# A change to a kernel

A Trainium2 kernel in raw Bass. Each change is traced through the code before it is run; then its result is given, and at the end why.

## The inputs

From the reference program:

~~~python
D_MODEL = 1024
BATCH = 1
SEQ = 256
DEPTH = 1
GRID_W = 64
MEM_LEN = 256
MEM_HEADS = 4
MEM_HEAD_DIM = 128
HEAD_DIM = 64
NA_HEADS = 8
NA_WIN_ROWS = 8
NA_WIN_COLS = 16
DIL_GROUPS = ((128, 1), (512, 4), (2048, 16))
DIL_HEADS_PER_GROUP = 4
DIL_HEADS = DIL_HEADS_PER_GROUP * len(DIL_GROUPS)
DIL_BLOCK = 128
T5_BUCKETS = 32
T5_MAX_DIST = 1024
N_EXPERTS = 32
TOP_K = 4
D_FF = D_MODEL
SWIGLU_ALPHA = 1.702
SWIGLU_LIMIT = 7.0
MOE_BLOCK = 128
RMS_EPS = 1e-6
NEG_INF = -1e30
N_BRANCH = 3
WIDTH_A = NA_HEADS * HEAD_DIM
WIDTH_B = DIL_HEADS * HEAD_DIM
WIDTH_B_OUT = DIL_HEADS_PER_GROUP * HEAD_DIM
WIDTH_C = MEM_HEADS * MEM_HEAD_DIM
IN_COLS = 3 * WIDTH_A + 3 * WIDTH_B + WIDTH_C + N_BRANCH * D_MODEL
kernel_name = "hybrid_gated_na_dilated_mem_moe_encoder"
_drawn_inputs = setup_inputs
def setup_inputs(seed: int = 0) -> dict:
    key = jax.random.key(seed)
    ks = jax.random.split(key, 24)
    f32 = jnp.float32
    nrm = lambda k, shape, s: jax.random.normal(k, shape, f32) * s
    L = DEPTH
    return {
        "x": nrm(ks[0], (BATCH, SEQ, D_MODEL), 1.0),
        "mem": nrm(ks[1], (BATCH, MEM_LEN, D_MODEL), 1.0),
        "attn_norm_g": 1.0 + nrm(ks[2], (L, D_MODEL), 0.02),
        "mem_norm_g": 1.0 + nrm(ks[3], (L, D_MODEL), 0.02),
        "w_in": nrm(ks[4], (L, D_MODEL, IN_COLS), D_MODEL ** -0.5),
        "w_mem_kv": nrm(ks[5], (L, D_MODEL, 2 * WIDTH_C), D_MODEL ** -0.5),
        "na_rpb": nrm(ks[6], (L, NA_HEADS, 2 * NA_WIN_ROWS - 1, 2 * NA_WIN_COLS - 1), 0.2),
        "t5_rel_bias": nrm(ks[7], (T5_BUCKETS, DIL_HEADS), 0.2),
        "w_branch_a": nrm(ks[8], (L, WIDTH_A, D_MODEL), WIDTH_A ** -0.5),
        "w_branch_b": nrm(ks[9], (L, WIDTH_B_OUT, D_MODEL), WIDTH_B_OUT ** -0.5),
        "w_branch_c": nrm(ks[10], (L, WIDTH_C, D_MODEL), WIDTH_C ** -0.5),
        "w_out": nrm(ks[11], (L, D_MODEL, D_MODEL), D_MODEL ** -0.5),
        "ffn_norm_g": 1.0 + nrm(ks[12], (L, D_MODEL), 0.02),
        "router_w": nrm(ks[13], (L, D_MODEL, N_EXPERTS), D_MODEL ** -0.5),
        "router_b": nrm(ks[14], (L, N_EXPERTS), 0.01),
        "expert_w_gate_up": nrm(ks[15], (L, N_EXPERTS, D_MODEL, 2 * D_FF), D_MODEL ** -0.5),
        "expert_b_gate_up": nrm(ks[16], (L, N_EXPERTS, 2 * D_FF), 0.02),
        "expert_w_down": nrm(ks[17], (L, N_EXPERTS, D_FF, D_MODEL), D_FF ** -0.5),
        "expert_b_down": nrm(ks[18], (L, N_EXPERTS, D_MODEL), 0.02),
        "final_norm_g": 1.0 + nrm(ks[19], (D_MODEL,), 0.02),
    }
def setup_inputs(seed=0):
    import zlib
    import numpy as np
    out = dict(_drawn_inputs(seed))
    spreads = {}
    factors = {'mem_norm_g': 5.021,
     'expert_b_gate_up': 5.124,
     'expert_b_down': 5.932,
     'final_norm_g': 8.055,
     'na_rpb': 2.867,
     't5_rel_bias': 6.426,
     'router_b': 3.416}
    for name, (base, spread) in spreads.items():
        noise = np.random.default_rng([zlib.crc32(name.encode()), seed]).standard_normal(out[name].shape)
        drawn = base * np.exp(spread * noise) if base else spread * noise
        out[name] = __import__('jax').numpy.asarray(drawn.astype(out[name].dtype))
    for name, factor in factors.items():
        out[name] = (out[name] * factor).astype(out[name].dtype)
    return out
~~~

## The kernel

This version passes the check below. Parts that the changes do not touch are left out, as marked.

~~~python
import math
from contextlib import ExitStack
import numpy as np
import concourse.bass as bass
from concourse import mybir
F32 = mybir.dt.float32
F32R = mybir.dt.float32r
I32 = mybir.dt.int32
ALU = mybir.AluOpType
ACT = mybir.ActivationFunctionType
AX_X = mybir.AxisListType.X
P = 128
D = 1024
KC = D // P
S = 256
T = S // P
MEM = 256
GRID_W, WIN_COLS, WIN_ROWS = 64, 16, 8
# ... lines 19 to 25 left out
EXPERTS, TOP_K = 32, 4
# ... lines 27 to 31 left out
BLK = 64
CHUNK = 2048
RING = 20
ARENA = 47600
# ... lines 36 to 42 stand in the diff
REL = 2 * S
IMG = 2 * P + 2
SLOTS_W = 256
FRONT = ([("mem", i) for i in range(4)] + [("in", i) for i in (15, 16)] + [("in", i) for i in range(15)]
         + [("in", i) for i in range(17, 21)]
         + [("branch_a", 0), ("in", 25), ("in", 26), ("branch_a", 1), ("in", 27), ("branch_c", 0), ("in", 28),
            ("branch_c", 1), ("in", 21), ("branch_b", 0), ("in", 22), ("in", 23), ("in", 24)]
# ... lines 50 to 55 stand in the diff
WIDE_LAST = [i + 1 for i in WIDE_FIRST]
# ... lines 57 to 62 stand in the diff
LAST_OF_B = (8, 11)
# ... lines 64 to 69 left out
STEP_SLOT = {s: i for i, s in STEP_AFTER.items()}
# ... lines 71 to 77 stand in the diff
QK_DONE, QKV_DONE = {"C": 6, "A": 10, "B": 18}, {"C": 6, "A": 12, "B": 21}
QKT = {0: 8, 1: 10, 2: 12, 3: 14, 6: 16, 7: 18, 8: 20, 9: 22, 10: 0, 11: 2, 15: 4, 16: 6}
# ... lines 80 to 85 left out
    kind, _, g = UNITS[u]
    return kind == "B" and g > 0
def image_rows(u):
    kind, j, g = UNITS[u]
    return 2 * j if kind == "A" else NA_HEADS + g * GROUP_HEADS + 2 * j
def unit_blocks(u):
    kind, j, g = UNITS[u]
# ... lines 93 to 96 left out
PART_PAIRS = ((0, 0), (1, 0), (0, 1))
def output_blocks(o):
    kind, j, _ = UNITS[last_unit_of(o)]
# ... lines 100 to 103 left out
    return gate_up_chunk(n + 1) + KC if n + 1 < EXPERTS else EXPERT_CHUNKS * EXPERTS - 4
# ... lines 105 to 111 stand in the diff
        order += [(n, *t) for t in (lent if n == LENT_TO else long if FIRST_LONG <= n < EXPERTS - 1 else short)]
        order += [(n - 1, *t) for t in (first_down if n == 1 else down if n < EXPERTS - 1 else end_down)]
# ... lines 114 to 122 left out
def build(nc, t):
    w_in = t["w_in"].rearrange("l (k p) c -> (l p) k c", p=P)
    w_mem = t["w_mem_kv"].rearrange("l (k p) c -> (l p) k c", p=P)
    w_out = t["w_out"].rearrange("l (k p) c -> (l p) k c", p=P)
# ... lines 127 to 132 left out
    with ExitStack() as ctx:
        def sb(name, shape, dt=F32):
            return ctx.enter_context(nc.sbuf_tensor(name, shape, dt))
        def sem(name):
            return ctx.enter_context(nc.semaphore(name))
        ident = sb("ident", [P, P])
        g_rows = sb("g_rows", [4 * KC, P])
        g_cols = sb("g_cols", [P, 4 * KC])
        eps = sb("eps", [P, 1])
        x = sb("x_tokens", [P, T, D])
        xn = sb("x_normed", [P, T, D])
        hHL = sb("h_T_parts", [P, 2, KC, S], F32R)
        h_at = nc.sbuf_base - 2 * KC * S * 4
        until_ranked = sb("until_ranked", [P, 512])
        rw = until_ranked[:, 0:KC * EXPERTS].rearrange("p (k e) -> p k e", k=KC)
        earlier, ones = until_ranked[:, 256:256 + P], until_ranked[:, 256 + P:512]
# ... lines 149 to 156 left out
        MOE0 = RING * CHUNK
        arena = nc.alloc_sbuf_tensor_at("arena", [P, ARENA], F32, offset=base)
        ring = arena[:, 0:RING * CHUNK].rearrange("p (r c) -> p r c", r=RING)
        def split_at(name, at, *dims):
            return nc.alloc_sbuf_tensor_at(name, [P, *dims], F32R, offset=base + 4 * at)
        def area(off, *dims):
            n = int(np.prod(dims))
            assert off + n <= ARENA
            flat = arena[:, off:off + n]
            if len(dims) == 2:
                return flat.rearrange("p (a b) -> p a b", a=dims[0])
            if len(dims) == 3:
                return flat.rearrange("p (a b c) -> p a b c", a=dims[0], b=dims[1])
            if len(dims) == 4:
                return flat.rearrange("p (a b c d) -> p a b c d", a=dims[0], b=dims[1], c=dims[2])
            return flat
# ... lines 173 to 175 left out
        v_at, qk_at = stats_at + 256, QK_SLOT * CHUNK
# ... lines 177 to 189 left out
        mem_n = area(GATE_SLOT * CHUNK, T, D)
        t5_rows = area(GATE_SLOT * CHUNK, REL)[0:DIL_HEADS, :]
# ... lines 192 to 208 stand in the diff
            half = v[:, :, 0:512] if lo >= 512 else mv
            return half[:, :, lo % 512:lo % 512 + width]
# ... lines 211 to 213 left out
        place = [MOE0]
        def moe(*dims):
# ... lines 216 to 228 stand in the diff
        wT_sel = moe(S)[0:EXPERTS, :]
        pick = split_at("pick", place[0], 2, 2 * BLK)
# ... lines 231 to 235 left out
        tmp_a, tmp_b, count = moe(T, EXPERTS), moe(T, EXPERTS), moe(EXPERTS)
        w_sel, keys = moe(T, EXPERTS), moe(T, EXPERTS + 4)
# ... lines 238 to 243 stand in the diff
        final = xn[:]
        ps = ctx.enter_context(nc.psum_tensor("ps", [P, 8, 512], F32))
        landed = [sem(f"landed{i}") for i in range(RING)]
        lent_in = {c: sem(f"lent_in{c}") for c in LENT}
        sums_open, overflow_added = sem("sums_open"), sem("overflow_added")
        first_in, t5_in_done, consts_in = sem("first_in"), sem("t5_in_done"), sem("consts_in")
# ... lines 250 to 257 left out
        chunk_used = sem("chunk_used")
        gcols_ps, gcols_ok = sem("gcols_ps"), sem("gcols_ok")
        t5_ps, t5_copied = sem("t5_ps"), sem("t5_copied")
        rstd_ready, x1T_act, x1T_dve, parts_ps, parts_in, square_parts = (
            sem("rstd_ready"), sem("x1T_act"), sem("x1T_dve"), sem("parts_ps"), sem("parts_in"), sem("square_parts"))
        x1_turned = sem("x1_turned")
        high_ready, low_ready = sem("high_ready"), sem("low_ready")
        normed, tile_normed = sem("normed"), sem("tile_normed")
        ones_ready, first_half_in = sem("ones_ready"), sem("first_half_in")
        turned = sem("turned")
        h_high, h_low = sem("h_high"), sem("h_low")
        sums_ready = sem("sums_ready")
# ... lines 270 to 275 stand in the diff
        pv_done, out_high, out_low = sem("pv_done"), sem("out_high"), sem("out_low")
# ... lines 277 to 288 left out
        dve_chain = sem("dve_chain")
# ... lines 290 to 300 stand in the diff
                       LENT[0]: [bias_flat[:, 0:512], bias_flat[:, 512:1024], until_ranked[:], until_routed],
# ... lines 302 to 313 left out
        def bcast(ap, axis, n):
            dims = [list(d) for d in ap.ap]
            return bass.AP(ap.tensor, ap.offset, dims[:axis] + [[0, n]] + dims[axis:])
# ... lines 317 to 329 left out
        def _(sp):
            def load_weights(e, j, m, r):
# ... lines 332 to 336 left out
                sp.dma_start(ring[:, r:r + m, :].rearrange("p r c -> p (r c)"), src).then_inc(landed[r], 16)
            def lend(c, first, n, place):
                e, j, _ = TRANSFERS[c]
                src = w_gu[bass.ds(e, 1), :, j * CHUNK + 512 * first:j * CHUNK + 512 * (first + n)].rearrange("o p c -> (o p) c")
                sp.dma_start(place, src).then_inc(lent_in[c], 16)
            for tt in range(T):
                sp.dma_start(mem_raw[:, tt, :], t["mem"].rearrange("b (t p) d -> (b p) t d", p=P)[:, tt, :]).then_inc(mem_in[tt], 16)
            sp.dma_start(ident[:], t["ident"]).then_inc(first_in, 16)
            sp.dma_start(g_rows[:], t["g_rows"]).then_inc(first_in, 16)
            for i in range(NF):
                if i == 1:
                    sp.dma_start(x[:], t["x"].rearrange("b (p t) d -> (b p) t d", p=P)).then_inc(x_in, 16)
# ... lines 349 to 355 stand in the diff
                if i in WIDE_FIRST or i in WIDE_LAST:
                    late = int(i in WIDE_LAST)
# ... lines 358 to 365 stand in the diff
                else:
                    src, dst = w_br[kind][:, :, n * 512:(n + 1) * 512], dst.rearrange("p (k c) -> p k c", k=4)
# ... lines 368 to 374 stand in the diff
                    if c == MEM_V_SLOT:
                        sp.wait_ge(branch_evac, 4)
                    if c == QK_SLOT:
                        sp.wait_ge(chunk_used, ONLY_B + 1)
# ... lines 379 to 381 left out
                if i == FRONT_RING - 1:
                    sp.dma_start(na_mask[:], t["na_mask"]).then_inc(consts_in, 16)
                    sp.dma_start(earlier, t["earlier"]).then_inc(consts_in, 16)
                    sp.dma_start(stack4[:], t["stack4"]).then_inc(consts_in, 16)
# ... lines 386 to 401 left out
            def load_bias():
                for part in range(2):
                    for h in range(2):
                        row = EXPERTS * (2 * part + h)
                        sp.dma_start(bias_raw[row:row + EXPERTS], b_gu[0].rearrange("e (b h c) -> h e b c", b=2, h=2)[h]
                                     ).then_inc(bias_in, 16)
# ... lines 408 to 416 stand in the diff
# ... lines 417 to 421 left out
            for c, (_, _, m) in TRANSFERS.items():
                if c < RING or c in LENT:
                    continue
                sp.wait_ge(chunk_used, NF + c - RING + m)
# ... lines 426 to 435 left out
            with sp.If(0 < n_over):
                sp.dma_start(far_iota, bass.AP(t["iota"].tensor, 0, [[0, P], [1, D]])).then_inc(iota_in, 16)
                with sp.Fori(0, MAX_OVERFLOW) as b:
                    with sp.If(b < n_over):
                        e_b = sp.value_load(ovf[0:1, bass.ds(b, 1)], min_val=0, max_val=EXPERTS - 1)
                        sp.wait_ge(chunk_used, b * EXPERT_CHUNKS + (NF + ALL_CHUNKS))
# ... lines 442 to 448 left out
        def _(pool):
            for i in range(NF):
                if i:
# ... lines 452 to 458 stand in the diff
            pool.wait_ge(rstd_ready, 1)
            nc.gpsimd.tensor_scalar(by_row(xn, 0), rows_of(x, 0), rstd[:, 2, 0:1], None, ALU.mult).then_inc(normed, 1)
        @block.tensor
        def _(pe):
            def mm(out, lhsT, rhs, start, stop, **kw):
                return nc.tensor.matmul(out, lhsT, rhs, start=start, stop=stop, **kw)
            def turn(src, m, first_bank):
                pe.wait_ge(normed, m + 1)
                for k in range(KC):
                    for tt in range(T):
                        last = nc.tensor.transpose(ps[:, first_bank + k // 2, (k % 2) * S + tt * P:(k % 2) * S + (tt + 1) * P],
                                                   src[:, tt, k * P:(k + 1) * P], ident[:])
                    if k % 2:
                        last.then_inc(turned, 1)
            pe.wait_ge(ones_ready, 1)
# ... lines 474 to 481 stand in the diff
                if u:
                    pe.wait_ge(scores_drained, u)
                else:
                    pe.wait_ge(h_low, 8)
# ... lines 486 to 516 left out
            def attend(u):
# ... lines 518 to 541 left out
                if kind == "C":
                    for hh in range(2):
                        for kt in range(T):
                            h = 2 * j + hh
# ... lines 546 to 562 stand in the diff
                    pe.wait_ge(high_ready, 2 * i + 1 + k // (kc // 2))
                if a == 2 and k == 0:
                    pe.wait_ge(low_ready, i + 1)
            def turn_merged(q):
                pe.wait_ge(merged_ready, q + 1)
                for k in range(2):
                    for tt in range(T):
# ... lines 570 to 607 stand in the diff
                w = [part.rearrange("p (k c) -> p k c", k=4) for part in (high_of(i), low_of(i))]
                bank = PLAIN[i - late] % 2
                for tt in range(T):
                    if not late and tt == 1 and i:
                        pe.wait_ge(front_evac, PLAIN[i])
                    for a, (ha, wa) in enumerate(PART_PAIRS):
                        for k in range(4):
                            if tt == 0:
                                parts_of_chunk(i, a, k, 4)
                            last = mm(ps[:, (bank + tt) % 2, :], h[:, ha, 4 * late + k, tt * P:(tt + 1) * P], w[wa][:, k, :],
                                      not late and a == 0 and k == 0, late == 1 and a == 2 and k == 3)
                    if late and tt == 0:
# ... lines 620 to 629 stand in the diff
                    pe.wait_ge(t5_in_done, 48)
                    mm(ps[0:DIL_HEADS, 7, :], t5_in[:], onehot[:], True, True).then_inc(t5_ps, 1)
                if kind.startswith("branch"):
                    pe.wait_ge(scores_drained, NU)
                    if i - PLAIN[i]:
                        pe.wait_ge(branch_evac, i - PLAIN[i])
                    pe.wait_ge(out_low, {"branch_a": 6, "branch_c": 2, "branch_b": 8}[kind])
                    outs = {"branch_a": (2, 3, 4, 5), "branch_c": (0, 1), "branch_b": (6, 7)}[kind]
                    high = [b + a for b, n_blocks in map(output_blocks, outs) for a in range(n_blocks)]
# ... lines 639 to 651 left out
                    last.then_inc(chunk_used, 1)
                elif i in WIDE_FIRST or i in WIDE_LAST:
                    if i in WIDE_FIRST:
# ... lines 655 to 669 stand in the diff
# ... lines 670 to 672 left out
                    if 0 <= s - PV_LAG < NU:
# ... lines 674 to 684 stand in the diff
                cols = slice(256 * half, 256 * half + 256)
                mm(ps[:, 7, cols], ident[:], x[:, 1, 512 + 256 * half:768 + 256 * half], half == 0, False, skip_group_check=True)
            open_half_with_x(0)
            pe.wait_ge(parts_in, 1)
# ... lines 689 to 857 left out
        def _(act):
# ... lines 859 to 867 left out
# ... lines 868 to 880 stand in the diff
                    act.wait_ge(chunk_used, i - 1)
                for h in range(2):
                    half = slice(h * CHUNK // 2, (h + 1) * CHUNK // 2)
                    nc.scalar.copy(high_of(i)[:, half], raw_of(i)[:, half]).then_inc(high_ready, 1)
            act.wait_ge(eps_ready, 1)
# ... lines 886 to 892 stand in the diff
            high_part(1)
            def exps(u):
# ... lines 895 to 897 left out
                for hh in range(2):
                    for tt in range(T):
                        p = scores[:, u % 4, hh, tt, 0:P if own_parity(u) else S]
                        last = nc.scalar.activation(p, p, ACT.Exp, bias=neg_max[:, o, 2 * hh + tt:2 * hh + tt + 1],
                                                    accum_out=exp_sum[:, u, 2 * hh + tt:2 * hh + tt + 1])
# ... lines 903 to 911 left out
            def move_wide(i, tt):
# ... lines 913 to 922 left out
                e.then_inc(front_evac, 1)
            for i, (kind, n) in enumerate(FRONT):
                if i == 1:
                    high_of_turned(hHL, 1, 1, range(4, 8))
                if i in WIDE_LAST:
                    act.wait_ge(wide_done, WIDE_LAST.index(i) + 1)
                    move_wide(i, 0)
# ... lines 930 to 936 stand in the diff
                if i in WIDE_LAST:
                    act.wait_ge(chunk_used, i + 1)
                    move_wide(i, 1)
                elif kind in ("mem", "in") and i not in WIDE_FIRST:
                    act.wait_ge(chunk_used, i + 1)
# ... lines 942 to 961 left out
# ... lines 962 to 971 stand in the diff
                    u = s - TURN_LAG
                    if 0 <= u < NU:
# ... lines 974 to 977 left out
                        nc.scalar.copy(pT[:, u % 2, 1, 0:k], ps[:, 7, 0:k * S].rearrange("p (k q) -> p k q", k=k)).then_inc(pT_act, 1)
# ... lines 979 to 983 left out
                    if 0 <= u < NU and u == last_unit_of(OUTPUT_OF[u]):
                        o = OUTPUT_OF[u]
# ... lines 986 to 1005 stand in the diff
            nc.scalar.mul(by_row(xn, 1), rows_of(x, 1), rstd[:, 2, 1:2]).then_inc(tile_normed, 1)
            act.wait_ge(top_ready, 1)
            for tt in range(T):
# ... lines 1009 to 1011 left out
            nc.scalar.copy(bias_parts[:], bias_raw[:]).then_inc(bias_high, 1)
# ... lines 1013 to 1065 left out
        def _(dve):
# ... lines 1067 to 1078 left out
            def low_of_turned(parts, turn_no, gain, banks, first=0):
                for q, bank in enumerate(banks, first):
# ... lines 1081 to 1094 stand in the diff
                    return vec.tensor_tensor(m, g, y, ALU.mult)
                link(vec.tensor_tensor(g, g, y, ALU.mult))
                return vec.tensor_tensor(m, m, g, ALU.add)
            vec.memset(eps[:], EPS).then_inc(eps_ready, 1)
# ... lines 1099 to 1105 stand in the diff
                else:
                    dve.wait_ge(first_half_in, 16)
# ... lines 1108 to 1114 stand in the diff
            vec.tensor_copy(t5_rows, ps[0:DIL_HEADS, 7, :]).then_inc(t5_copied, 1)
            for i, (kind, n) in enumerate(FRONT):
                if kind in ("branch_a", "branch_c"):
                    dve.wait_ge(chunk_used, i + 1)
                    dve.wait_ge(front_evac, PLAIN[i])
                    merge(ps[:, 2:4, :], int(kind != "branch_c"), 512 * n, 512, kind == "branch_c").then_inc(branch_evac, 1)
                if ONLY_B <= i < OUT0:
                    q = i - ONLY_B
                    dve.wait_ge(chunk_used, ONLY_B + 1)
                    dve.wait_ge(front_evac, PLAIN[i + 1])
                    b = 2 + 2 * (q // 2)
# ... lines 1126 to 1146 stand in the diff
                    s = STEP_AFTER[i]
                    if s < NU:
# ... lines 1149 to 1155 left out
                        for tt in range(T):
                            src = ps[:, 2:4, tt * S:(tt + 1) * S]
                            dst = src if kind_u == "A" else scores[:, s % 4, :, tt, :]
# ... lines 1159 to 1204 left out
                    if 0 <= u < NU and u == last_unit_of(OUTPUT_OF[u]):
                        dve.wait_ge(out_high, OUTPUT_OF[u] + 1)
                        high, low, src = output_parts(OUTPUT_OF[u])
                        vec.tensor_tensor(low, src, high.bitcast(F32), ALU.subtract).then_inc(out_low, 1)
            link(vec.memset(logits[:, :, EXPERTS:], SENTINEL))
            link(vec.memset(keys[:, :, EXPERTS:], -NO_SLOT))
            vec.memset(b_tmp[:], 0.0).then_inc(gu_drained, 1)
# ... lines 1212 to 1218 stand in the diff
                link(vec.scalar_tensor_tensor(logits[:, tt, 0:EXPERTS], ps[:, 0, 128 + tt * EXPERTS:128 + (tt + 1) * EXPERTS],
                                              rstd[:, 2, tt:tt + 1], rb[:], ALU.mult, ALU.add))
            for tt in range(T):
                link(vec.max(top8[:, tt, :], logits[:, tt, :]))
            vec.tensor_scalar(neg_top, top8[:, :, 0], -1.0, None, ALU.mult).then_inc(top_ready, 1)
# ... lines 1224 to 1332 left out
    half = T5_BUCKETS // 2
# ... lines 1334 to 1348 left out
    col = np.arange(GRID_W)
# ... lines 1350 to 1383 left out
~~~

## The check

Each version is built for the chip and then run in the instruction-level simulator with its race detector on. The run must end, and the outputs must be finite and agree with the reference within bounds. A version can fail by a data race, a semaphore race, a deadlock, NaN or inf, wrong values, a read of memory that it has not written, or a refusal by the build. The simulator fills memory that was never written with NaN and refuses most reads of bytes that still belong to an earlier tile. The race detector takes semaphore waits and drains, with what follows from them, as order. Queue order serves between TensorE's matmuls and transposes, except in the row-tile case below; on another engine it does not order a compute instruction's write after an earlier compute instruction's read, whatever the distance. It also counts as data races, when nothing orders them, two engines on one PSUM bank and 32-partition quadrant, reads included; two matmuls from different row tiles of one tiling mode into one bank and quadrant; and two Pool instructions in which different Q7 cores both read or both write the same 16 partitions, the cores being counted from each operand's start partition. A wait on an engine's compute instruction covers its earlier compute instructions. Most reads of SBUF or PSUM bytes last written under another tensor's name are refused, padding included.

## Change 1, to the kernel above

~~~diff
--- before.py
+++ after.py
@@ -36,7 +36,7 @@
 MEM_V_SLOT, SCORE_SLOT, GATE_SLOT, QK_SLOT = 7, 8, 10, 17
 FRONT_SLOT, FRONT_RING = 12, 4
 HIGH_SLOTS = (11, 16)
-LATE_HIGHS = {40: 0, 41: 1}
+LATE = {40: 1, 41: 0}
 IMAGES = 3
 EXPERT_CHUNKS = 12
 MAX_OVERFLOW = S * TOP_K // BLK
@@ -50,6 +50,7 @@
          + [("out", i) for i in range(4)])
 NF = len(FRONT)
 OUT0 = NF - 4
+assert tuple(LATE) == (NF - 2, NF - 1)
 LAST_A, ONLY_B = FRONT.index(("branch_a", 1)), FRONT.index(("branch_b", 0))
 WIDE = (("mem", 2), ("in", 4), ("in", 12), ("in", 17), ("in", 19), ("in", 25))
 WIDE_FIRST = [i for i, chunk in enumerate(FRONT) if chunk in WIDE]
@@ -57,6 +58,7 @@
 assert all(FRONT[i + 1] == (FRONT[i][0], FRONT[i][1] + 1) for i in WIDE_FIRST)
 PLAIN = [sum(not kind.startswith("branch") for kind, _ in FRONT[:i]) for i in range(NF + 1)]
 MERGE_BANK = (6, 7, 2, 3)
+OUT_BANK = ((PLAIN[OUT0] % 2, (PLAIN[OUT0] + 1) % 2), (6, 7))
 UNITS = [("C", 0, 0), ("C", 1, 0)] + [("A", j, 0) for j in range(4)] + [("B", j, g) for j in range(2) for g in range(3)]
 NU = len(UNITS)
 OUTPUT_OF = [0, 1, 2, 3, 4, 5, 6, 6, 6, 7, 7, 7]
@@ -71,7 +73,7 @@
 DOWN_BIAS_AT = {10: (0, 0), 11: (0, 1), 12: (1, 0), 13: (1, 1)}
 IMAGE_AFTER = {u: 9 if u < 2 + IMAGES else STEP_SLOT[u - IMAGES] + FRONT_RING for u in range(2, NU)}
 EARLY_AFTER = {8: (0,), 12: (2,), 16: (4,), 20: (6,), 34: (8,), 36: (7,), 38: (17,)}
-FIRST_LAP = {10: 39, 14: 40, 16: 40, 12: NF, 18: NF}
+FIRST_LAP = {12: 38, 10: 39, 14: 40, 16: 40, 18: 40, 19: NF}
 FIRST_LONG = 4
 LENT_TO = 6
 LENT = tuple(EXPERT_CHUNKS * LENT_TO + j for j in (1, 2, 3))
@@ -105,7 +107,7 @@
 def transfers():
     short, long, down = [(j, 2) for j in range(0, KC, 2)], [(0, 4), (4, 4)], [(KC, 2), (KC + 2, 2)]
     end_down = [(KC, 2), (KC + 2, 1), (KC + 3, 1)]
-    first_down = [(KC, 1), (KC + 1, 1), (KC + 2, 2)]
+    first_down = [(KC + j, 1) for j in range(4)]
     order = [(0, 0, 2), (0, 2, 2), (0, 4, 2), (0, 6, 1), (0, 7, 1)]
     for n in range(1, EXPERTS):
         lent = [(0, 4), (4, 1), (5, 1), (6, 1), (7, 1)]
@@ -192,17 +194,21 @@
         scores = ring[:, SCORE_SLOT:SCORE_SLOT + 2, :].rearrange("p a (b h t k) -> p (a b) h t k", b=2, h=2, t=2)
         qkP = split_at("attention_parts", qk_at, 24, S)
         mkP = split_at("memory_parts", MEM_V_SLOT * CHUNK + T * MEM_HEADS * MEM_HD, MEM_HEADS, MEM)
-        mergedHL = split_at("merged_T_parts", qk_at + 8 * S, 2, KC, S)
+        mergedHL = split_at("merged_T_parts", qk_at + 8 * S, 2, 2, KC // 2, S)
         mHL = split_at("mem_T_parts", qk_at + 8 * S, 2, KC, MEM)
         w_high = [split_at("w_high", HIGH_SLOTS[0] * CHUNK, CHUNK), split_at("w_high_odd", HIGH_SLOTS[1] * CHUNK, CHUNK)]
         w_low = [split_at(f"w_low{'abcd'[r]}", (FRONT_SLOT + r) * CHUNK, CHUNK) for r in range(FRONT_RING)]
         late_high = nc.alloc_sbuf_tensor_at("late_high", [P, 2, CHUNK], F32R, offset=h_at)
+        late_raw = area(MOE0, 2, CHUNK)
+        late_low = split_at("late_low", MOE0, 2, CHUNK)
         def raw_of(i):
+            if i in LATE:
+                return late_raw[:, LATE[i], :]
             return ring[:, FRONT_SLOT + i % FRONT_RING, :]
         def high_of(i):
-            return late_high[:, LATE_HIGHS[i], :] if i in LATE_HIGHS else w_high[i % 2][:]
+            return late_high[:, LATE[i], :] if i in LATE else w_high[i % 2][:]
         def low_of(i):
-            return w_low[i % FRONT_RING][:]
+            return late_low[:, LATE[i], :] if i in LATE else w_low[i % FRONT_RING][:]
         def gate_cols(buf, lo, width):
             if buf:
                 return gates[:, :, lo:lo + width]
@@ -216,13 +222,11 @@
             at = place[0]
             place[0] += int(np.prod(dims))
             return area(at, *dims)
-        x1T = area(MOE0, KC, S)
-        sq_tmp = xn[:, :, 0:SLOTS_W]
+        x1T = xn[:].rearrange("p t c -> p (t c)").rearrange("p (k s) -> p k s", k=KC)
         P_pair, PW = moe(T, 2 * BLK), moe(T, 2 * BLK)
         WT = moe(2, S)
         ends_le = area(place[0], MAX_OVERFLOW, EXPERTS)
         gate_c, up_c = moe(512), moe(512)
-        iota, part_sums = moe(BLK), moe(T, 4)
         router_parts = area(place[0], S)
         sig = moe(512)
         y_sb, aT = gate_c, moe(4, P)
@@ -238,6 +242,8 @@
         okeys = moe(T, EXPERTS)
         extra, ends = moe(EXPERTS), moe(EXPERTS)
         ovf_f = moe(MAX_OVERFLOW)
+        assert place[0] >= MOE0 + 2 * CHUNK
+        iota, part_sums = moe(BLK), moe(T, 2)
         behind_work = area(ARENA - CHUNK, CHUNK)
         assert place[0] <= ARENA - CHUNK
         final_g, far_iota, b_dn = x[:, 0, :], x[:, 1, :], x[0:EXPERTS, 1, :]
@@ -270,6 +276,8 @@
         sq_done, std_ready = sem("sq_done"), sem("std_ready")
         probs_exp = sem("probs_exp")
         front_evac, wide_done = sem("front_evac"), sem("wide_done")
+        late_in = {i: sem(f"late_in{i}") for i in LATE}
+        rw_scaled = sem("rw_scaled")
         scores_ready, scores_drained = sem("scores_ready"), sem("scores_drained")
         max_ready, exp_done, inverse_ready, divided = sem("max_ready"), sem("exp_done"), sem("inverse_ready"), sem("divided")
         probs_turned, pT_dve, pT_act = sem("probs_turned"), sem("pT_dve"), sem("pT_act")
@@ -290,11 +298,14 @@
         eps_ready = sem("eps_ready")
         block = ctx.enter_context(nc.Block())
         def front_landed(eng, i):
-            eng.wait_ge(landed[FRONT_SLOT + i % FRONT_RING], 16 * (i // FRONT_RING + 1))
+            if i in LATE:
+                eng.wait_ge(late_in[i], 16)
+            else:
+                eng.wait_ge(landed[FRONT_SLOT + i % FRONT_RING], 16 * (i // FRONT_RING + 1))
         def ring_slot(c):
             return c % RING
         def front_fills(r):
-            return len(range(r - FRONT_SLOT, NF, FRONT_RING)) if FRONT_SLOT <= r < FRONT_SLOT + FRONT_RING else 0
+            return len(range(r - FRONT_SLOT, NF - len(LATE), FRONT_RING)) if FRONT_SLOT <= r < FRONT_SLOT + FRONT_RING else 0
         x_flat = x[:].rearrange("p t c -> p (t c)")
         bias_flat = bias_raw[:].rearrange("p b c -> p (b c)")
         lent_pieces = {LENT[2]: [behind_work[:, 512 * i:512 * (i + 1)] for i in range(4)],
@@ -349,7 +360,7 @@
                     sp.dma_start(t5_in[0:T5_BUCKETS, :], t["t5_rel_bias"]).then_inc(t5_in_done, 16)
                     sp.dma_start(t5_in[T5_BUCKETS:T5_BUCKETS + 3, :], t["group_of_head"]).then_inc(t5_in_done, 16)
                     sp.dma_start(onehot[:], t["bucket_onehot"]).then_inc(t5_in_done, 16)
-                if i >= FRONT_RING:
+                if FRONT_RING <= i and i not in LATE:
                     sp.wait_ge(chunk_used, i - FRONT_RING + 1)
                 kind, n = FRONT[i]
                 dst = raw_of(i)
@@ -358,8 +369,11 @@
                     first = (n - late) * SLOTS_W
                     src = {"mem": w_mem, "in": w_in}[kind][:, 4 * late:4 * late + 4, first:first + 2 * SLOTS_W]
                     dst = dst.rearrange("p (k c) -> p k c", k=4)
-                elif kind in ("mem", "in", "out"):
-                    src = {"mem": w_mem, "in": w_in, "out": w_out}[kind][:, :, n * SLOTS_W:(n + 1) * SLOTS_W]
+                elif kind == "out":
+                    src = w_out[:, 4 * (n // 2):4 * (n // 2) + 4, 512 * (n % 2):512 * (n % 2) + 512]
+                    dst = dst.rearrange("p (k c) -> p k c", k=4)
+                elif kind in ("mem", "in"):
+                    src = {"mem": w_mem, "in": w_in}[kind][:, :, n * SLOTS_W:(n + 1) * SLOTS_W]
                     dst = dst.rearrange("p (k c) -> p k c", k=KC)
                 elif kind == "branch_b":
                     src, dst = w_br[kind], dst.rearrange("p (k c) -> p k c", k=2)
@@ -368,7 +382,7 @@
                 if i == 0:
                     sp.dma_start(dst[:, 0:KC // 2], src[:, 0:KC // 2]).then_inc(first_half_in, 16)
                     dst, src = dst[:, KC // 2:], src[:, KC // 2:]
-                sp.dma_start(dst, src).then_inc(landed[FRONT_SLOT + i % FRONT_RING], 16)
+                sp.dma_start(dst, src).then_inc(late_in[i] if i in LATE else landed[FRONT_SLOT + i % FRONT_RING], 16)
                 for c in EARLY_AFTER.get(i, ()):
                     if c == SCORE_SLOT:
                         sp.wait_ge(pv_done, NU)
@@ -408,9 +422,10 @@
             sp.wait_ge(merged_ready, 4)
             sp.dma_start(iota, bass.AP(t["iota"].tensor, 0, [[0, P], [1, BLK]])).then_inc(iota_in, 16)
             for c, used in FIRST_LAP.items():
+                if used == NF:
+                    sp.wait_ge(chunk_used, NF - 1)
+                    load_bias()
                 sp.wait_ge(chunk_used, used)
-                if c == 12:
-                    load_bias()
                 load_weights(*TRANSFERS[c], ring_slot(c))
             sp.wait_ge(normed, 3)
             sp.wait_ge(tile_normed, 1)
@@ -452,7 +467,7 @@
                     front_landed(pool, i)
                 for h in range(2):
                     half = slice(h * CHUNK // 2, (h + 1) * CHUNK // 2)
-                    pool.wait_ge(high_ready, 2 * i + h + 1)
+                    pool.wait_ge(high_ready, 2 * i + h + 1 if i else 2)
                     last = nc.gpsimd.tensor_tensor(low_of(i)[:, half], raw_of(i)[:, half],
                                                    high_of(i)[:, half].bitcast(F32), ALU.subtract)
                 last.then_inc(low_ready, 1)
@@ -474,8 +489,8 @@
             for _ in range(WARM):
                 mm(ps[:, 5, 0:P], ones, ones, True, True)
             pe.wait_ge(first_in, 32)
-            nc.tensor.transpose(ps[:, 6, 0:4 * KC], g_rows[:], ident[0:4 * KC, 0:4 * KC]).then_inc(gcols_ps, 1)
-            turn(mem_n, 0, 0)
+            nc.tensor.transpose(ps[:, 3, 0:4 * KC], g_rows[:], ident[0:4 * KC, 0:4 * KC]).then_inc(gcols_ps, 1)
+            turn(mem_n, 0, 4)
             def head_scores(u):
                 kind, j, g = UNITS[u]
                 pe.wait_ge(front_evac, QK_DONE[kind])
@@ -546,17 +561,16 @@
                             last = mm(ps[:, 4 + o % 2, hh * S:(hh + 1) * S], mv[:, kt, h * P:(h + 1) * P],
                                       pT[:, u % 2, hh, kt, :], kt == 0, kt == T - 1)
                 last.then_inc(pv_done, 1)
-            def turn_x1(s):
-                pe.wait_ge(front_evac, PLAIN[OUT0 + s + 1])
-                for k in range(2):
-                    for tt in range(T):
-                        last = nc.tensor.transpose(ps[:, 2 + s, k * S + tt * P:k * S + (tt + 1) * P],
-                                                   x[:, tt, (2 * s + k) * P:(2 * s + k + 1) * P], ident[:])
-                last.then_inc(x1_turned, 1)
+            def turn_x1(ks, tt, evacuated):
+                pe.wait_ge(front_evac, PLAIN[OUT0] + evacuated)
+                for k in ks:
+                    last = nc.tensor.transpose(ps[:, 2 + k // 2, (k % 2) * S + tt * P:(k % 2) * S + (tt + 1) * P],
+                                               x[:, tt, k * P:(k + 1) * P], ident[:])
+                return last
             def router_part(s):
                 pe.wait_ge(x1T_dve if s % 2 else x1T_act, s // 2 + 1)
                 for k in range(2):
-                    last = mm(ps[32 * s:32 * s + EXPERTS, 6, 0:S], rw[:, 2 * s + k, :], x1T[:, 2 * s + k, :], k == 0, k == 1)
+                    last = mm(ps[32 * s:32 * s + EXPERTS, OUT_BANK[0][1], 0:S], rw[:, 2 * s + k, :], x1T[:, 2 * s + k, :], k == 0, k == 1)
                 return last
             def parts_of_chunk(i, a, k, kc):
                 if a == 0 and k % (kc // 2) == 0:
@@ -570,38 +584,50 @@
                         last = nc.tensor.transpose(ps[:, MERGE_BANK[q], k * S + tt * P:k * S + (tt + 1) * P],
                                                    xn[:, tt, (2 * q + k) * P:(2 * q + k + 1) * P], ident[:])
                 last.then_inc(turned, 1)
-            def products(i, h, weights_out, turn_no=None):
+            def products(i, h, weights_out):
                 w = [part.rearrange("p (k c) -> p k c", k=KC) for part in (high_of(i), low_of(i))]
                 for b in range(2):
                     for a, (ha, wa) in enumerate(PART_PAIRS):
                         for k in range(KC):
                             if b == 0:
                                 parts_of_chunk(i, a, k, KC)
-                                if turn_no is not None and a < 2 and k % 2 == 0:
-                                    pe.wait_ge(h_low if a else h_high, 4 * turn_no + k // 2 + 1)
                             if weights_out:
                                 lhsT, rhs = w[wa][:, k, b * P:(b + 1) * P], h[:, ha, k, :]
                             else:
                                 lhsT, rhs = h[:, ha, k, b * P:(b + 1) * P], w[wa][:, k, :]
                             last = mm(ps[:, PLAIN[i] % 2, b * S:(b + 1) * S], lhsT, rhs, a == 0 and k == 0, a == 2 and k == KC - 1)
                 last.then_inc(chunk_used, 1)
-            def first_output():
-                i = OUT0
-                w = [part.rearrange("p (k c) -> p k c", k=KC) for part in (high_of(i), low_of(i))]
-                order = [(a, k, b) for b in range(T) for a in range(2) for k in range(4)]
-                order += [(2, k, b) for b in range(T) for k in range(4)]
-                for q in (2, 3):
-                    order += [(a, k, b) for a in range(3) for k in (2 * q, 2 * q + 1) for b in range(T)]
+            def first_products():
+                w = [part.rearrange("p (k c) -> p k c", k=KC) for part in (high_of(0), low_of(0))]
+                order = [(a, k, b) for b in range(2) for a in range(2) for k in range(KC)]
+                order += [(2, k, b) for b in range(2) for k in range(KC)]
                 for step, (a, k, b) in enumerate(order):
                     ha, wa = PART_PAIRS[a]
-                    if (a, k, b) == (0, 4, 0):
-                        turn_merged(3)
                     if b == 0:
-                        parts_of_chunk(i, a, k, KC)
+                        parts_of_chunk(0, a, k, KC)
                         if a < 2 and k % 2 == 0:
-                            pe.wait_ge(h_low if a else h_high, 8 + k // 2 + 1)
-                    last = mm(ps[:, PLAIN[i] % 2, b * S:(b + 1) * S], mergedHL[:, ha, k, b * P:(b + 1) * P], w[wa][:, k, :],
-                              step == 0, (a, k) == (2, KC - 1), skip_group_check=True)
+                            pe.wait_ge(h_low if a else h_high, k // 2 + 1)
+                    last = mm(ps[:, 0, b * S:(b + 1) * S], w[wa][:, k, b * P:(b + 1) * P], mHL[:, ha, k, :], step == 0, (a, k) == (2, KC - 1),
+                              skip_group_check=True)
+                last.then_inc(chunk_used, 1)
+            def out_products(i):
+                late, half = (i - OUT0) // 2, (i - OUT0) % 2
+                w = [part.rearrange("p (k c) -> p k c", k=4) for part in (high_of(i), low_of(i))]
+                pe.wait_ge(h_low, 8 + 2 + 2 * late)
+                for tt in range(T):
+                    if i == OUT0 and tt:
+                        pe.wait_ge(front_evac, PLAIN[OUT0])
+                    for a, (ha, wa) in enumerate(PART_PAIRS):
+                        for k in range(4):
+                            if tt == 0:
+                                parts_of_chunk(i, a, k, 4)
+                            last = mm(ps[:, OUT_BANK[half][tt], :], mergedHL[:, late, ha, k, tt * P:(tt + 1) * P], w[wa][:, k, :],
+                                      not late and a == 0 and k == 0, late == 1 and a == 2 and k == 3)
+                    if late and tt == 0:
+                        last.then_inc(wide_done, 1)
+                        if half:
+                            turn_x1(range(4), 0, 1)
+                            turn_x1(range(4), 1, 2).then_inc(x1_turned, 1)
                 last.then_inc(chunk_used, 1)
             def wide_products(i, h):
                 late = int(i in WIDE_LAST)
@@ -620,10 +646,7 @@
                         last.then_inc(wide_done, 1)
                 last.then_inc(chunk_used, 1)
             for i, (kind, n) in enumerate(FRONT):
-                if i == 0:
-                    pe.wait_ge(h_low, 1)
                 if i == 1:
-                    pe.wait_ge(gcols_ok, 1)
                     turn(xn, 1, 4)
                 if i == 4:
                     pe.wait_ge(h_low, 8)
@@ -655,15 +678,17 @@
                         pe.wait_ge(front_evac, PLAIN[i] - 1)
                     wide_products(i, {"mem": mHL, "in": hHL}[kind])
                 else:
-                    if i >= 2:
+                    if 2 <= i <= OUT0:
                         pe.wait_ge(front_evac, PLAIN[i] - 1)
-                    if i == OUT0:
-                        first_output()
+                    if i == 0:
+                        first_products()
+                    elif kind == "out":
+                        out_products(i)
                     else:
-                        products(i, {"mem": mHL, "in": hHL, "out": mergedHL}[kind],
-                                 (kind == "mem" and n < 2) or (kind == "in" and n in QKT), {0: 0}.get(i))
-                if i > OUT0:
-                    turn_x1(i - OUT0 - 1)
+                        products(i, {"mem": mHL, "in": hHL}[kind],
+                                 (kind == "mem" and n < 2) or (kind == "in" and n in QKT))
+                if i == OUT0:
+                    turn_merged(3)
                 if i in STEP_AFTER:
                     s = STEP_AFTER[i]
                     if s < NU:
@@ -674,11 +699,15 @@
                         attend(s - PV_LAG)
                 if ONLY_B < i < OUT0:
                     turn_merged(i - ONLY_B - 1)
-            turn_x1(3)
-            pe.wait_ge(consts_in, 96)
-            for c in range(4):
+            turn_x1(range(4, 8), 0, 3).then_inc(x1_turned, 1)
+            pe.wait_ge(rw_scaled, 1)
+            router_part(0)
+            turn_x1((4, 5), 1, 4).then_inc(x1_turned, 1)
+            turn_x1((6, 7), 1, 5).then_inc(x1_turned, 1)
+            for c in range(1, 4):
                 last = router_part(c)
             last.then_inc(parts_ps, 1)
+            pe.wait_ge(consts_in, 96)
             def open_with_x(tt, hn):
                 return mm(ps[:, 4 + 2 * tt + hn, :], ident[:], x[:, tt, 512 * hn:512 * (hn + 1)], True, False, skip_group_check=True)
             def open_half_with_x(half):
@@ -868,13 +897,14 @@
             def high_of_turned(parts, turn_no, gain, banks, first=0):
                 for q, bank in enumerate(banks, first):
                     act.wait_ge(turned, 4 * turn_no + q + 1)
-                    if gain is None:
-                        last = nc.scalar.copy(parts[:, 0, 2 * q:2 * q + 2, :], ps[:, bank, :].rearrange("p (k t) -> p k t", k=2))
-                    else:
-                        for k in (2 * q, 2 * q + 1):
-                            last = nc.scalar.mul(parts[:, 0, k, :], ps[:, bank, (k % 2) * S:(k % 2 + 1) * S],
-                                                 g_cols[:, gain * KC + k:gain * KC + k + 1])
+                    for k in (2 * q, 2 * q + 1):
+                        last = nc.scalar.mul(parts[:, 0, k, :], ps[:, bank, (k % 2) * S:(k % 2 + 1) * S],
+                                             g_cols[:, gain * KC + k:gain * KC + k + 1])
                     last.then_inc(h_high, 1)
+            def high_of_merged(q):
+                act.wait_ge(turned, 8 + q + 1)
+                nc.scalar.copy(mergedHL[:, q // 2, 0, 2 * (q % 2):2 * (q % 2) + 2, :],
+                               ps[:, MERGE_BANK[q], :].rearrange("p (k t) -> p k t", k=2)).then_inc(h_high, 1)
             def high_part(i):
                 front_landed(act, i)
                 if i >= 2:
@@ -886,7 +916,7 @@
             nc.scalar.activation(sumsq[:, 3, 0:1], eps[:], ACT.Sqrt)
             square_sums(mem_raw, mem_n, 0, arrive=mem_in)
             act.wait_ge(gcols_ok, 1)
-            high_of_turned(mHL, 0, 0, range(4))
+            high_of_turned(mHL, 0, 0, range(4, 8))
             act.wait_ge(x_in, 16)
             square_sums(x, xn, 1)
             act.wait_ge(high_ready, 2)
@@ -930,7 +960,7 @@
                 merging = ONLY_B < i < OUT0
                 if i in STEP_AFTER and 0 <= STEP_AFTER[i] - TURN_LAG < NU:
                     divide(STEP_AFTER[i] - TURN_LAG)
-                if i + 2 < NF and not merging:
+                if i + 2 < NF and not merging and i != OUT0:
                     high_part(i + 2)
                 if i - 1 in STEP_AFTER and STEP_AFTER[i - 1] in LAST_OF_B:
                     exps(STEP_AFTER[i - 1])
@@ -962,10 +992,11 @@
                     e.then_inc(front_evac, 1)
                 if merging:
                     q = i - ONLY_B - 1
-                    high_of_turned(mergedHL, 2, None, MERGE_BANK[q:q + 1], q)
+                    high_of_merged(q)
                     high_part(i + 2)
                     if i == OUT0 - 1:
-                        high_of_turned(mergedHL, 2, None, MERGE_BANK[3:], 3)
+                        high_part(OUT0 + 2)
+                        high_of_merged(3)
                         nc.scalar.activation(sumsq[:, 3, 0:1], eps[:], ACT.Sqrt)
                 if i in STEP_AFTER:
                     s = STEP_AFTER[i]
@@ -986,20 +1017,23 @@
                         act.wait_ge(pv_done, u + 1)
                         high, _, src = output_parts(o)
                         nc.scalar.copy(high, src).then_inc(out_high, 1)
-            for c in range(4):
-                act.wait_ge(front_evac, PLAIN[OUT0 + c + 1])
-                if c:
-                    act.wait_ge(square_parts, c)
-                for tt in range(T):
-                    last = nc.scalar.activation(sq_tmp[:, tt, :], x[:, tt, c * SLOTS_W:(c + 1) * SLOTS_W], ACT.Square,
-                                                accum_out=part_sums[:, tt, c:c + 1])
-                last.then_inc(square_parts, 1)
-                if c % 2 == 0:
-                    act.wait_ge(x1_turned, c + 1)
-                    for k in (2 * c, 2 * c + 1):
-                        last = nc.scalar.mul(x1T[:, k, :], ps[:, 2 + c, (k % 2) * S:(k % 2 + 1) * S],
-                                             g_cols[:, 2 * KC + k:2 * KC + k + 1])
-                    last.then_inc(x1T_act, 1)
+            def squares(tt, half, evacuated):
+                act.wait_ge(front_evac, PLAIN[OUT0] + evacuated)
+                if tt or half:
+                    act.wait_ge(square_parts, 2 * half + tt)
+                nc.scalar.activation(ps[:, OUT_BANK[0][0], :], x[:, tt, 512 * half:512 * half + 512], ACT.Square,
+                                     accum_out=part_sums[:, tt, half:half + 1]).then_inc(square_parts, 1)
+            squares(0, 0, 1)
+            squares(1, 0, 2)
+            act.wait_ge(x1_turned, 1)
+            nc.scalar.copy(x1T[:, 0:2, :], ps[:, 2, :].rearrange("p (k t) -> p k t", k=2)).then_inc(x1T_act, 1)
+            squares(0, 1, 3)
+            act.wait_ge(x1_turned, 2)
+            for b in range(2):
+                nc.scalar.copy(x1T[:, 4 + 2 * b:6 + 2 * b, 0:P], ps[:, 4 + b, :].rearrange("p (k t) -> p k t", k=2)[:, :, 0:P])
+            act.wait_ge(x1_turned, 3)
+            nc.scalar.copy(x1T[:, 4:6, P:2 * P], ps[:, 4, :].rearrange("p (k t) -> p k t", k=2)[:, :, P:2 * P]).then_inc(x1T_act, 1)
+            squares(1, 1, 5)
             act.wait_ge(sums_ready, 1)
             nc.scalar.activation(rstd[:, 2, :], sumsq[:, 2, :], ACT.Sqrt, scale=1.0 / D, bias=eps[:, 0:1]).then_inc(std_ready, 1)
             act.wait_ge(rstd_ready, 1)
@@ -1081,14 +1115,16 @@
                     dve.wait_ge(h_high, 4 * turn_no + q + 1)
                     high = parts[:, 0, 2 * q:2 * q + 2, :].bitcast(F32)
                     src = ps[:, bank, :].rearrange("p (k t) -> p k t", k=2)
-                    if gain is None:
-                        last = vec.tensor_tensor(parts[:, 1, 2 * q:2 * q + 2, :], src, high, ALU.subtract)
-                    else:
-                        for k in range(2):
-                            c = gain * KC + 2 * q + k
-                            last = vec.scalar_tensor_tensor(parts[:, 1, 2 * q + k, :], src[:, k, :], g_cols[:, c:c + 1],
-                                                            high[:, k, :], ALU.mult, ALU.subtract)
+                    for k in range(2):
+                        c = gain * KC + 2 * q + k
+                        last = vec.scalar_tensor_tensor(parts[:, 1, 2 * q + k, :], src[:, k, :], g_cols[:, c:c + 1],
+                                                        high[:, k, :], ALU.mult, ALU.subtract)
                     last.then_inc(h_low, 1)
+            def low_of_merged(q):
+                dve.wait_ge(h_high, 8 + q + 1)
+                ks = slice(2 * (q % 2), 2 * (q % 2) + 2)
+                vec.tensor_tensor(mergedHL[:, q // 2, 1, ks, :], ps[:, MERGE_BANK[q], :].rearrange("p (k t) -> p k t", k=2),
+                                  mergedHL[:, q // 2, 0, ks, :].bitcast(F32), ALU.subtract).then_inc(h_low, 1)
             def merge(y, gate_buf, lo, width, add):
                 m, g = xn[:, :, lo:lo + width], gate_cols(gate_buf, lo, width)
                 if not add:
@@ -1099,7 +1135,7 @@
             vec.memset(ones, 1.0).then_inc(ones_ready, 1)
             normalise(mem_raw, mem_n, 0)
             dve.wait_ge(gcols_ps, 1)
-            vec.tensor_copy(g_cols[:], ps[:, 6, 0:4 * KC]).then_inc(gcols_ok, 1)
+            vec.tensor_copy(g_cols[:], ps[:, 3, 0:4 * KC]).then_inc(gcols_ok, 1)
             for h in range(2):
                 if h:
                     front_landed(dve, 0)
@@ -1108,7 +1144,7 @@
                 half = slice(h * CHUNK // 2, (h + 1) * CHUNK // 2)
                 vec.tensor_copy(high_of(0)[:, half], raw_of(0)[:, half]).then_inc(high_ready, 1)
             dve.wait_ge(gcols_ok, 1)
-            low_of_turned(mHL, 0, 0, range(4))
+            low_of_turned(mHL, 0, 0, range(4, 8))
             normalise(x, xn, 1)
             low_of_turned(hHL, 1, 1, range(4, 8))
             dve.wait_ge(t5_ps, 1)
@@ -1126,21 +1162,31 @@
                     merge(ps[:, b:b + 2, (q % 2) * SLOTS_W:(q % 2 + 1) * SLOTS_W], 1, q * SLOTS_W, SLOTS_W, True
                           ).then_inc(merged_ready, 1)
                     if q:
-                        low_of_turned(mergedHL, 2, None, MERGE_BANK[q - 1:q], q - 1)
+                        low_of_merged(q - 1)
                     if q == 3:
-                        low_of_turned(mergedHL, 2, None, MERGE_BANK[3:], 3)
-                if kind == "out":
-                    dve.wait_ge(chunk_used, i + 1)
-                    xs = x[:, :, n * SLOTS_W:(n + 1) * SLOTS_W]
-                    vec.tensor_tensor(xs, xs, ps[:, PLAIN[i] % 2, :].rearrange("p (t c) -> p t c", t=2), ALU.add
-                                      ).then_inc(front_evac, 1)
-                    if n in (1, 3):
-                        dve.wait_ge(x1_turned, n + 1)
-                        for k in (2 * n, 2 * n + 1):
-                            last = vec.tensor_scalar(x1T[:, k, :], ps[:, 2 + n, (k % 2) * S:(k % 2 + 1) * S],
-                                                     g_cols[:, 2 * KC + k:2 * KC + k + 1], None, ALU.mult)
-                        last.then_inc(x1T_dve, 1)
-                    if n == 3:
+                        low_of_merged(3)
+                if i == 8:
+                    dve.wait_ge(consts_in, 96)
+                    vec.tensor_tensor(rw, rw, bcast(g_cols[:, 2 * KC:3 * KC], 2, EXPERTS), ALU.mult).then_inc(rw_scaled, 1)
+                if kind == "out" and n >= 2:
+                    half = n - 2
+                    for tt in range(T):
+                        if tt:
+                            dve.wait_ge(chunk_used, i + 1)
+                        else:
+                            dve.wait_ge(wide_done, len(WIDE_LAST) + half + 1)
+                        width = 256 if half and tt else 512
+                        for first in range(0, 512, width):
+                            xs = x[:, tt, 512 * half + first:512 * half + first + width]
+                            vec.tensor_tensor(xs, xs, ps[:, OUT_BANK[half][tt], first:first + width], ALU.add
+                                              ).then_inc(front_evac, 1)
+                        if half and not tt:
+                            dve.wait_ge(x1_turned, 1)
+                            vec.tensor_copy(x1T[:, 2:4, :], ps[:, 3, :].rearrange("p (k t) -> p k t", k=2)).then_inc(x1T_dve, 1)
+                    if half:
+                        dve.wait_ge(x1_turned, 4)
+                        vec.tensor_copy(x1T[:, 6:8, P:2 * P], ps[:, 5, :].rearrange("p (k t) -> p k t", k=2)[:, :, P:2 * P]
+                                        ).then_inc(x1T_dve, 1)
                         dve.wait_ge(square_parts, 4)
                         vec.tensor_reduce(sumsq[:, 2, :], part_sums, AX_X, ALU.add).then_inc(sums_ready, 1)
                 if i in STEP_AFTER:
@@ -1212,7 +1258,7 @@
             dve.wait_ge(std_ready, 3)
             vec.reciprocal(rstd[:, 2, :], rstd[:, 2, :]).then_inc(rstd_ready, 1)
             dve.wait_ge(parts_ps, 1)
-            vec.tensor_copy(router_parts, ps[:, 6, 0:S]).then_inc(parts_in, 1)
+            vec.tensor_copy(router_parts, ps[:, OUT_BANK[0][1], 0:S]).then_inc(parts_in, 1)
             dve.wait_ge(rstd_ready, 1)
             dve.wait_ge(router_ps, 1)
             for tt in range(T):
~~~

### Trace

1. The hunks in order.
- Constants: `LATE = {40: 1, 41: 0}`, `OUT_BANK`, and `FIRST_LAP` with keys 12, 10, 14, 16, 18, 19. `first_down` becomes four single chunks.
- Layout: `mergedHL` is laid out by K half. `late_raw` and `late_low` sit at `MOE0`. `x1T` becomes a view of `xn`, `sq_tmp` goes, and `iota` and `part_sums` move above `MOE0 + 2 * CHUNK`.
- Semaphores `late_in` and `rw_scaled` are new.
- SP: out chunks load as 4 K blocks x 512 columns, late chunks take no ring wait, and `load_bias` waits for `NF - 1`.
- Pool: the wait on `high_ready` for chunk 0 is 2.
- PE: the gain transpose goes to bank 3 and the memory turn to banks 4 to 7. `first_products`, `out_products` and the new `turn_x1` appear, and the router writes `OUT_BANK[0][1]`.
- Act: `high_of_merged`, one more `high_part`, squares written to PSUM, and plain copies into `x1T`.
- DVE: `low_of_merged`, the scaling of `rw`, evacuation by token tile, and copies into `x1T`.

2. Numbers. The first 38 chunks hold 5 branches, the branches before `out`, so `NF` = 42, `OUT0` = 38 and `PLAIN[38]` = 33. `OUT_BANK` = ((1, 0), (6, 7)). The assertion on `LATE` holds. `ONLY_B` = 34.

3. Does the first lap overwrite live slots? Slots 12 and 13 last carry chunks 36 and 37, which end at count 38. Slot 11 carries the high part of chunk 38 and is freed at 39. Slots 14, 15 and 16 carry chunks 38 and 39, freed at 40. `mergedHL` starts at `qk_at + 8 * S`, which is slot 18. Its first half (2 x 4 x 256 = 2048 words) is read by chunks 38 and 39 only, and its second half is slot 19, taken at 42. Transfer 18 is now one chunk long, so it stays off slot 19.

4. When may chunks 40 and 41 land at `MOE0`? SP is in order. After chunk 34 it waits `pv_done` NU, after chunk 36 `branch_evac` 4, and before chunk 39 `chunk_used` 36. Attention and its branches have ended. Other occupants of that region are declared in omitted lines. The space assertions there cannot be totalled from the printed sizes either.

5. Output products. Chunks 38 and 39 use `late` = 0 with halves 0 and 1, and chunks 40 and 41 use `late` = 1. Starts occur only for `not late and a == 0 and k == 0`, one group per bank, each 512 columns. Half 0 accumulates in banks 1 and 0, half 1 in 6 and 7. The second tile of chunk 38 waits `front_evac` 33, so bank 0 has been emptied. `h_low` is required at 10, then 12, which are two and four merged parts. `turn_merged(3)` is issued after chunk 38, before chunk 40 asks for 12. No cycle appears.

6. Evacuations. For chunk 40, tile 0 waits `wide_done` 7 and takes `front_evac` to 34. Tile 1 waits `chunk_used` 41 and gives 35. For chunk 41, tile 0 waits `wide_done` 8 and gives 36, then tile 1 gives 37 and 38 in two 256-column pieces. These match the `evacuated` arguments 1 to 5.

7. The `x1` turns on PE. `turn_x1(range(4), ...)` fills banks 2 and 3 with both tiles and increments `x1_turned` to 1. After the loop `turn_x1(range(4, 8), 0, 3)` writes `ps[:, 4, ...]` and `ps[:, 5, ...]` for tile 0 and increments to 2. PE then does `router_part(0)`, which waits `x1T_act` 1. Next comes `turn_x1((4, 5), 1, 4)`, which writes bank 4 columns 128:256 and 384:512 and waits only `front_evac` 37.

8. Who reads bank 4 meanwhile? Act waits `x1_turned` 2 and then issues `nc.scalar.copy(x1T[:, 4 + 2 * b:6 + 2 * b, 0:P], ps[:, 4 + b, :]...[:, :, 0:P])` for b = 0 and 1. These copies increment nothing until the later `x1T_act` 2. Does `front_evac` 37 order them before PE's write? That count comes from DVE after `chunk_used` 42 and `x1_turned` 1, and DVE has not waited on these Act copies. `x1T_act` 1 is set before them.

9. So Act's read of bank 4 and PE's transpose into bank 4 are unordered, on all four quadrants. The columns are disjoint, but the Trainium skill's PSUM page says collisions go by bank and quadrant whatever the bytes. The same holds for Act's read of bank 5 (b = 1) against `turn_x1((6, 7), 1, 5)`, which waits `front_evac` 38. This is a bank conflict that nothing closes.

10. The move of `x1T` into `xn`. First writes: Act's copy after `x1_turned` 1 follows PE's merged turns, which were the last readers of the merged values. That side is closed. Last readers: `router_part(1)` to `router_part(3)` read `x1T[:, 2 * s + k, :]` on PE. Next writers: Pool's `tensor_scalar(by_row(xn, 0), ...)` after `rstd_ready` 1, and Act's `mul(by_row(xn, 1), ...)` after the same.

11. Does `rstd_ready` cover the router? DVE copies `x1T[:, 6:8, P:2 * P]`, waits `square_parts` 4 and reduces. Act makes the root, DVE waits `std_ready` 3 and increments `rstd_ready`. Only after that comes `dve.wait_ge(parts_ps, 1)`. The last PE event in that chain is `x1_turned` 4, which was issued before `router_part(1)`. The reads of k = 2 to 7 are therefore unordered with both writers. The body of `by_row` is omitted, but each call writes one part of `xn`, whose 2048 words are all `x1T`. A second race stands.

12. Remaining places.
- `squares` writes bank 1 after `front_evac` 34, when chunk 40's tile 0 has been read out.
- The router writes bank 0 after 36, with tile 1 gone at 35.
- The factor for `rw` is a broadcast of `g_cols` in SBUF, legal for DVE. DVE's wait on `consts_in` 96 at i = 8 depends on where the other constant loads are issued, in omitted lines.
- The memory turn uses banks 4 to 7 and the gain transpose bank 3. WARM writes bank 5 earlier on the same PE queue.
- Chunk 0's high parts come from DVE, whose second increment covers the first, so Pool's wait for 2 is sound.
- `load_bias` at 41 relies on the omitted place of `bias_raw`; the swapped `LATE` indices are consistent with the upper half being free.

13. Weighing. The layout and the counts hold where printed. Two orderings are missing. Act's tile 0 copies from banks 4 and 5 are unordered with PE's tile 1 transposes into them, and that pair is met first. The writes of normalised `xn` against the router's reads of `x1T` come after it. Neither has a closing wait in printed lines. The forecast is a data race report, with small chances that omitted lines give a deadlock or a build assertion first.

Verdict before the run: it fails with a data race (chance of passing: 5 in 100).

### Result

The version failed with a data race.

~~~text
PsumBankConflict: PSUM bank conflict (core 0): PE WRITE(ps) and the earlier Activation READ(ps) both use PSUM bank 4, partitions 0-31, and nothing orders them: the earlier instruction is Activation instruction #264 and engine PE is only synchronized with Activation instructions through #262.
Prior Instruction I-6148 : ACT TensorCopy wait:S[x1_turned]>=2 out=[dt.float32@x_normed_set+1024:[[2048, 128], [256, 2], [1, 128]]] in=[dt.float32@ps_set+2048:[[4096, 128], [256, 2], [1, 128]]] 
Current Instruction I-2861 :  PE Matmult wait:S[front_evac]>=37 out=[dt.float32@ps_set+2176:[[4096, 128], [1, 128]]] in=[dt.float32@ident_set:[[128, 128], [1, 128]], dt.float32@x_tokens_set+1536:[[2048, 128], [1, 128]]] start_tensor_calc=True stop_tensor_calc=True is_transpose=True tile_size=(128, 128) tile_position=(0, 0) 
~~~

## Trying a fix

Steps 7 to 9 found it: I-6148 is Act's b = 0 copy behind `x1_turned` 2, I-2861 the first transpose of `turn_x1((4, 5), 1, 4)` behind `front_evac` 37, both in bank 4. Bank 5 has the same gap. The second race of steps 10 and 11 is mended too.

~~~diff
--- before.py
+++ after.py
@@ -279,4 +279,5 @@
         late_in = {i: sem(f"late_in{i}") for i in LATE}
         rw_scaled = sem("rw_scaled")
+        x1_half_read = sem("x1_half_read")
         scores_ready, scores_drained = sem("scores_ready"), sem("scores_drained")
         max_ready, exp_done, inverse_ready, divided = sem("max_ready"), sem("exp_done"), sem("inverse_ready"), sem("divided")
@@ -473,4 +474,5 @@
                 last.then_inc(low_ready, 1)
             pool.wait_ge(rstd_ready, 1)
+            pool.wait_ge(parts_ps, 1)
             nc.gpsimd.tensor_scalar(by_row(xn, 0), rows_of(x, 0), rstd[:, 2, 0:1], None, ALU.mult).then_inc(normed, 1)
         @block.tensor
@@ -703,4 +705,5 @@
             pe.wait_ge(rw_scaled, 1)
             router_part(0)
+            pe.wait_ge(x1_half_read, 1)
             turn_x1((4, 5), 1, 4).then_inc(x1_turned, 1)
             turn_x1((6, 7), 1, 5).then_inc(x1_turned, 1)
@@ -1031,5 +1034,6 @@
             act.wait_ge(x1_turned, 2)
             for b in range(2):
-                nc.scalar.copy(x1T[:, 4 + 2 * b:6 + 2 * b, 0:P], ps[:, 4 + b, :].rearrange("p (k t) -> p k t", k=2)[:, :, 0:P])
+                last = nc.scalar.copy(x1T[:, 4 + 2 * b:6 + 2 * b, 0:P], ps[:, 4 + b, :].rearrange("p (k t) -> p k t", k=2)[:, :, 0:P])
+            last.then_inc(x1_half_read, 1)
             act.wait_ge(x1_turned, 3)
             nc.scalar.copy(x1T[:, 4:6, P:2 * P], ps[:, 4, :].rearrange("p (k t) -> p k t", k=2)[:, :, P:2 * P]).then_inc(x1T_act, 1)
@@ -1038,4 +1042,5 @@
             nc.scalar.activation(rstd[:, 2, :], sumsq[:, 2, :], ACT.Sqrt, scale=1.0 / D, bias=eps[:, 0:1]).then_inc(std_ready, 1)
             act.wait_ge(rstd_ready, 1)
+            act.wait_ge(parts_ps, 1)
             nc.scalar.mul(by_row(xn, 1), rows_of(x, 1), rstd[:, 2, 1:2]).then_inc(tile_normed, 1)
             act.wait_ge(top_ready, 1)
~~~

The increment sits on Act's b = 1 copy, so PE's wait covers both reads before it writes banks 4 and 5. Act needs only `front_evac` 36 and `x1_turned` 2 by then, so no cycle forms. `parts_ps` follows the last router read of `x1T`, and its inputs do not need either writer of `xn`. No existing count moves. Left-out users of `MOE0`, `x1T` or the PSUM banks may hide another race, which is the main risk. Chance of passing: 80 in 100.

The patched version passed the check.

The pass confirms that PE's wait on `x1_half_read` closes the reported conflict. The bank 5 pair and the two `parts_ps` waits had no run of their own, and the patched version was not run on a chip. "Act needs only `front_evac` 36 and `x1_turned` 2" is false: `squares(0, 1, 3)` also waits for `square_parts` 2, which Act raises itself. Given up: the overlap of tile 1's turns with Act's tile 0 copies from banks 4 and 5, and of normalisation with the router products.

## Why change 1 failed

The deciding rule is in the message and the PSUM page of the Trainium skill: bank and quadrant count, so disjoint columns do not help. Before the change each `turn_x1(s)` wrote a bank of its own, `2 + s`, once and with both tiles, so no turn refilled a bank that Act was emptying.

The second race, which no run reported, rests on the check's rule that a write after another engine's read needs a wait. Before the change `x1T` lay at `MOE0`, apart from `xn`, so the writes of the normalised rows could not reach it.

A chip would be harmed if copy and transpose overlap: the PSUM page reports `PSUM_COLLISION` and wrong data for such reads (not run for this kernel).

The trace in hindsight. The forecast of a data race was right. Steps 7 to 9 decided it. Recounted, these hold: `NF` 42, `PLAIN[38]` 33, `wide_done` 7 and 8, `front_evac` 34 to 38.

Step 1's "one more `high_part`" is wrong as a count: the diff adds `high_part(OUT0 + 2)` at `i == OUT0 - 1` and drops the same call at `i == OUT0`, so the call moves and none is added.

Steps 4, 11 and 12 lean partly on left-out lines: the other users of `MOE0`, the body of `by_row`, and the places of `consts_in` and `bias_raw`. The pass of the patched version shows that none of these made the check fail.

To carry over. When a change fills the same quadrants of a PSUM bank in two passes, check that the second write is ordered after the other engine's read of the first pass, since a count raised by another engine does not cover that read unless that engine is itself ordered after it by waits and drains, with what follows from them, and separate columns do not help. When a buffer is moved onto another's bytes, as `x1T` onto `xn`, check that the next writer is ordered after every earlier reader.
